# A change to a kernel

A Trainium2 kernel in raw Bass. Each change is traced through the code before it is run; then its result is given, and at the end why.

## The inputs

From the reference program:

~~~python
D_MODEL = 1024
BATCH = 1
SEQ = 256
DEPTH = 2
N_META = 16
HEAD_DIM = 64
A_Q_HEADS = D_MODEL // HEAD_DIM
A_KV_HEADS = A_Q_HEADS // 4
IDX_HEADS = 8
IDX_DIM = 64
B_HEADS = D_MODEL // HEAD_DIM
D_FF = 4 * D_MODEL
BLOCK = 128
TOPK_MAX = 256
ROPE_THETA = 10000.0
EPS = 1e-6
N_A = DEPTH // 2
N_B = DEPTH - N_A
A_Q_W = A_Q_HEADS * HEAD_DIM
A_KV_W = A_KV_HEADS * HEAD_DIM
IDX_Q_W = IDX_HEADS * IDX_DIM
A_SPLITS = (A_Q_W, A_Q_W + A_KV_W, A_Q_W + 2 * A_KV_W,
            A_Q_W + 2 * A_KV_W + IDX_Q_W, A_Q_W + 2 * A_KV_W + IDX_Q_W + IDX_DIM)
A_IN_W = A_SPLITS[-1] + IDX_HEADS
B_W = B_HEADS * HEAD_DIM
KV_IN_W = 2 * B_W + B_HEADS
N_MIXERS = 2
N_CONV_LAYERS = (DEPTH + N_MIXERS - 1) // N_MIXERS
N_ATTN_LAYERS = DEPTH // N_MIXERS
CONV_WIDTH = 3
ATT_HEADS = 8
ATT_HEAD_DIM = D_MODEL // (2 * ATT_HEADS)
Q_BLOCK = 128
PEER_HEADS = 8
PEER_KEYS = 128
PEER_N_EXPERTS = PEER_KEYS * PEER_KEYS
PEER_TOPK = 16
PEER_QK_DIM = 256
PEER_HALF = PEER_QK_DIM // 2
def setup_inputs(seed=0):
    out = dict(first_inputs(seed))
    for name, value in second_inputs(seed + 1).items():
        if name != "x":
            out[name + "_2"] = value
    return out
def setup_inputs(seed=0):
    import zlib
    import numpy as np
    out = dict(_drawn_inputs(seed))
    spreads = {}
    factors = {'a_q_gain': 8.0,
     'a_k_gain': 8.0,
     'kv_norm': 6.09,
     'kv_k_gain': 8.0,
     'b_q_gain': 8.0,
     'attn_subln_g_2': 23.29}
    for name, (base, spread) in spreads.items():
        noise = np.random.default_rng([zlib.crc32(name.encode()), seed]).standard_normal(out[name].shape)
        drawn = base * np.exp(spread * noise) if base else spread * noise
        out[name] = __import__('jax').numpy.asarray(drawn.astype(out[name].dtype))
    for name, factor in factors.items():
        out[name] = (out[name] * factor).astype(out[name].dtype)
    return out
~~~

## The kernel

This version passes the check below. Parts that the changes do not touch are left out, as marked.

~~~python
import math
from contextlib import ExitStack
import numpy as np
import concourse.bass as bass
from concourse import mybir
F32 = mybir.dt.float32
F32R = mybir.dt.float32r
U32 = mybir.dt.uint32
ALU = mybir.AluOpType
ACT = mybir.ActivationFunctionType
AX = mybir.AxisListType
P = 128
D = 1024
KC = D // P
SEQ = 256
N_META = 16
T = SEQ + N_META
FF = 4 * D
HD = 64
HEADS = 16
TILE_N = 512
CPT = TILE_N // P
EPS = 1e-6
LN_EPS = 1e-5
NEG = -1.0e30
# ... lines 26 to 30 left out
A_HEADS = 8
# ... lines 32 to 44 left out
G_W2 = [15, 40]
# ... lines 46 to 48 left out
G_PQ = [56, 68]
N_TILES = 72
VEC = {}
# ... lines 52 to 69 left out
def build(nc, xT_in, w_stream, ada_w, tab_in, vec_in, alibi_in, subkeys, experts, lam_in, subln_in, out):
    ctx = ExitStack()
    with ctx:
        def sb(name, shape, dt=F32):
            return ctx.enter_context(nc.sbuf_tensor(name, shape, dt))
        def sem(name):
            return ctx.enter_context(nc.semaphore(name))
# ... lines 77 to 89 left out
        alibi = sb("alibi", [P, A_HEADS, SEQ])
        adaM = sb("adaM", [P, 4, 24])
        c_silu = sb("c_silu", [P, KC])
# ... lines 93 to 100 left out
        banks = [ctx.enter_context(nc.psum_tensor(f"bank{i}", [P, TILE_N], F32)) for i in range(8)]
# ... lines 102 to 113 left out
                return ap.rearrange(f"p ({' '.join(names)}) -> p {' '.join(names)}",
                                    **{k: s for k, s in zip(names, shape)})
            take.at = at
            return take
# ... lines 118 to 126 stand in the diff
        m = carve(ATT)
        h1l = arena_twin("h1l", [P, 32, T], m.at[0])
        h1T = m(32, T)
        h1h = arena_twin("h1h", [P, 32, T], m.at[0])
# ... lines 131 to 148 left out
        ptA = [m(1, HEADS, N_META), m(2, HEADS, P), m(3, HEADS, P)]
# ... lines 150 to 247 left out
        def vcol(name, i=0, n=1):
            at, _ = VEC[name]
            return vec[:, at + i:at + i + n]
        ident, ones = table("ident"), table("ones")
        causal = table("causal")
        x2 = xT[:, :, N_META:T]
        x_landed, const_landed, alibi_landed = sem("x_landed"), sem("const_landed"), sem("alibi_landed")
        lam_landed = sem("lam_landed")
        sk_landed = sem("sk_landed")
        w_landed = [sem(f"w_landed{s}") for s in range(2)]
        hi_done, lo_done = sem("hi_done"), sem("lo_done")
        hn_hi, hn_split, kv_hi, kv_split = sem("hn_hi"), sem("hn_split"), sem("kv_hi"), sem("kv_split")
        ot_split, h1_hi, h1_split = sem("ot_split"), sem("h1_hi"), sem("h1_split")
        mod_hi, mod_split, zc_hi, zc_split = sem("mod_hi"), sem("mod_split"), sem("zc_hi"), sem("zc_split")
        lin_done = sem("lin_done")
        sq_ready, ss_ready, rt_ready, hn_ready = sem("sq_ready"), sem("ss_ready"), sem("rt_ready"), sem("hn_ready")
        res_done = sem("res_done")
        dve_seq, act_seq, pool_seq = sem("dve_seq"), sem("act_seq"), sem("pool_seq")
        ki_roped, wi_ready, qi_roped, v_ready = sem("ki_roped"), sem("wi_ready"), sem("qi_roped"), sem("v_ready")
        pair_sq, pair_ss, pair_rt, pair_done = sem("pair_sq"), sem("pair_ss"), sem("pair_rt"), sem("pair_done")
        logit_done, logit_relu, logit_used = sem("logit_done"), sem("logit_relu"), sem("logit_used")
        ident_ready = sem("ident_ready")
        s_done, sm_done, nmx_done, exp_done = sem("s_done"), sem("sm_done"), sem("nmx_done"), sem("exp_done")
        p_scaled, pt_done, pt_copied, pt_copied2, pv_done = (
            sem("p_scaled"), sem("pt_done"), sem("pt_copied"), sem("pt_copied2"), sem("pv_done"))
# ... lines 273 to 280 stand in the diff
            sem("xn_ready"), sem("mean_done"), sem("xc_done"), sem("sq2_done"), sem("var_done"), sem("rt2_done"),
            sem("ln_done"))
        hrow_done, hrow_copied, pq_copied, sk_done, sc_copied = (
            sem("hrow_done"), sem("hrow_copied"), sem("pq_copied"), sem("sk_done"), sem("sc_copied"))
        ts_shift, ts_exp, idx_ready, gate_ready = sem("ts_shift"), sem("ts_exp"), sem("idx_ready"), sem("gate_ready")
        g_landed = [sem(f"g_landed{r}") for r in range(RING)]
        slot_used = [sem(f"slot_used{r}") for r in range(RING)]
        dot_done, diag_ready, f_copied, ft_done = (
            sem("dot_done"), sem("diag_ready"), sem("f_copied"), sem("ft_done"))
        d_qk, d_v, d_s, d_smd, d_nm, d_exp, d_ad, d_ptd, d_ptc, d_pvd, d_oc, d_sqd, d_ssd, d_rtd, d_on = (
            sem("d_qk"), sem("d_v"), sem("d_s"), sem("d_smd"), sem("d_nm"), sem("d_exp"), sem("d_ad"), sem("d_ptd"),
            sem("d_ptc"), sem("d_pvd"), sem("d_oc"), sem("d_sqd"), sem("d_ssd"), sem("d_rtd"), sem("d_on"))
        lam_sum, lam_exp = sem("lam_sum"), sem("lam_exp")
        out_done = sem("out_done")
# ... lines 295 to 312 left out
        def _(sp):
# ... lines 314 to 318 left out
            with sp.Fori(1, N_TILES // 2) as p:
# ... lines 320 to 322 left out
            sp.wait_ge(ln_done, 4 * KC)
            sp.dma_start(out, x2).then_inc(out_done, 16)
            sp.wait_ge(out_done, 16)
# ... lines 326 to 361 stand in the diff
                nc.gpsimd.tensor_tensor(wlo[:, g % 2, :, cols], wring[:, g % 2, :, cols], whi[:, :, cols].bitcast(F32),
                                        ALU.subtract).then_inc(lo_done, 1)
            for layer in range(2):
                g0 = G_PQ[layer]
                def gather(s):
# ... lines 367 to 372 left out
                    pool.indirect_dma_start(
                        g_ring[:, r], None, experts[layer],
                        bass.IndirectOffsetOnAxis(idx[:, s // SLOTS, s % SLOTS:s % SLOTS + 1], 0)).then_inc(g_landed[r], 16)
                for c in range(CPT):
                    split_lo(g0 + 1, c)
                pool.wait_ge(hrow_done, 4 * layer + 4)
                for s in range(RING):
                    gather(s)
                    if s % 2:
                        split_lo(g0 + 2, s // 2)
                for c in range(CPT):
                    split_lo(g0 + 3, c)
# ... lines 385 to 387 left out
        def _(pe):
            mm = nc.tensor.matmul
            def parts(hi, lo, n0, n1):
                return lambda kc: (hi[:, kc, n0:n1], lo[:, kc, n0:n1])
            def wparts(g, kc, c0, c1):
                return whi[:, kc, c0:c1], wlo[:, g % 2, kc, c0:c1]
            def mm3(dst, a, b, start, stop):
                mm(dst, a[0], b[0], start=start, stop=False)
                mm(dst, a[0], b[1], start=False, stop=False)
                return mm(dst, a[1], b[0], start=False, stop=stop)
# ... lines 398 to 408 left out
                if inc:
                    last.then_inc(lin_done, inc)
            def after(sem_, n):
# ... lines 412 to 418 stand in the diff
                last.then_inc(ss_ready, 1)
            def attention(layer):
                N = N_QUADS[layer]
                def scores(n):
# ... lines 423 to 426 left out
                    if layer == 0:
                        for half in range(2):
                            for b in range(4):
# ... lines 430 to 432 left out
                                last = mm(banks[b][0:nq, 0:w], qA[g, 2 * x + half, q0:w], kA[g, half, 0:w], start=half == 0,
# ... lines 434 to 436 left out
                    else:
                        for b in range(4):
# ... lines 439 to 441 left out
                            mm(banks[b][0:nq, 0:w], qB[g, 2 * x + b // 2, q0 - N_META:w - N_META], kB[g, 2 * x + b // 2, 0:w],
                               start=True, stop=False)
                        for b in range(4):
                            h = 4 * x + b
                            for part in (cth, ctl):
                                last = mm(banks[b][0:nq, 0:w], negsel_r[0:16, h:h + 1].to_broadcast([16, nq]), part[0:16, 0:w],
# ... lines 448 to 511 left out
            def mlp(layer, n0):
                n = T - n0
                g0 = G_W1[layer]
                rhs = parts(hTh, hTl, n0, T)
                def up(p, s, wait):
                    for c in range(CPT):
                        if wait:
                            pe.wait_ge(relu_done, p * (2 * CPT) + (32 * layer + CPT * (s - 1) + c + 1))
                        pe.wait_ge(lo_done, p * (2 * CPT) + (CPT * (g0 + s) + c + 1))
                        for kc in range(KC):
                            if not wait and c == 0:
                                pe.wait_ge(hn_split, 8 * (1, 3)[layer] + kc + 1)
                            last = mm3(banks[c][:, 0:n], wparts(g0 + s, kc, c * P, (c + 1) * P), rhs(kc), kc == 0,
# ... lines 525 to 528 left out
                with pe.Fori(1, 4) as p:
                    up(p, 0, True)
                    up(p, 1, True)
                for j in range(2):
                    for kb in range(4):
                        g = G_W2[layer] + 4 * j + kb
                        if j == 0:
                            pe.wait_ge(h1_split, 32 * layer + 8 * kb + 8)
                        for c in range(CPT):
# ... lines 538 to 541 left out
                            pe.wait_ge(lo_done, CPT * g + c + 1)
                            for kc in range(KC):
                                last = mm3(banks[c][:, 0:n], wparts(g, kc, c * P, (c + 1) * P),
                                           parts(h1h, h1l, 0, n)(kb * KC + kc), kb == 0 and kc == 0,
# ... lines 546 to 554 stand in the diff
            h_all = parts(hTh, hTl, 0, T)
            chunk(G_KI, 0, banks[0][:, 0:T], h_all, after(hn_split, 0))
            chunk(G_KI, 1, banks[1][:, 0:T], h_all)
            for r in (1, 2):
                q0, nq = ROWS[r]
                rows(G_KI, 2 * P, IDX_HEADS, banks[2][:, 8 * (r - 1):8 * r], parts(hTh, hTl, q0, q0 + nq), 1)
# ... lines 561 to 570 left out
            for r, (q0, nq) in enumerate(ROWS):
                dst = banks[2][0:nq, 0:256] if r == 0 else banks[3][:, 256 * (r - 1):256 * r]
                rows(G_KV, 2 * P, 256, dst, parts(hTh, hTl, q0, q0 + nq), 0 if r == 0 else 1)
            def pair_sums(n):
# ... lines 575 to 577 left out
                mm(banks[4 + n % 2][:, 0:T], table("block32"), sq_pair[:, n % 2, 0], start=True, stop=False)
                mm(banks[4 + n % 2][:, 0:T], table("block32"), sq_pair[:, n % 2, 1], start=False,
# ... lines 580 to 582 left out
            for n in range(2 * IDX_HEADS):
# ... lines 584 to 591 left out
                mm(bank, qiA[g, 2 * (h // 4) + 1, q0:w], kiA[g, 1, 0:w], start=False, stop=True).then_inc(logit_done, 1)
# ... lines 593 to 621 left out
            def chunk_sums(n):
# ... lines 623 to 626 left out
                mm(banks[4 + n % 2][:, 0:w], table("block64"), sq_k[:, n % 2, 0:w], start=True,
                   stop=True).then_inc(pair_ss, 1)
            def normed_chunks(g0, n0, w, rhs):
                for x in range(8):
                    n, g, c = n0 + x, g0 + x // CPT, x % CPT
# ... lines 632 to 636 left out
                chunk_sums(n0 + 7)
# ... lines 638 to 640 left out
            for x in range(2):
                g = G_BV + x
                for half in range(2):
                    c0 = half * TILE_N // 2
                    for r, (q0, nq) in enumerate(ROWS):
                        if x and half == 0:
                            pe.wait_ge(v_ready, 3 + r + 1)
                        rows(g, c0, TILE_N // 2, banks[r][0:nq, c0:c0 + TILE_N // 2], parts(kvh, kvl, q0, q0 + nq),
# ... lines 649 to 651 left out
            normed_chunks(G_BQ, 8, SEQ, parts(hTh, hTl, N_META, T))
            pe.wait_ge(pair_done, 5 + 16)
            pe.wait_ge(c_ready, 1)
            pe.wait_ge(ident_ready, 2)
# ... lines 656 to 664 stand in the diff
                    pe.wait_ge(ada_ready, 4)
                for kc in range(KC):
                    pe.wait_ge(xn_ready, (0, 16, 24, 40)[i] + kc + 1)
                    last = mm(banks[4][:, 0:SEQ], table("ones_mean"), xnT[:, kc], start=kc == 0, stop=kc == KC - 1)
                last.then_inc(mean_done, 1)
                for kc in range(KC):
                    pe.wait_ge(sq2_done, 8 * i + kc + 1)
                    last = mm(banks[5][:, 0:SEQ], table("ones_mean"), sq2T[:, kc], start=kc == 0, stop=kc == KC - 1)
                last.then_inc(var_done, 1)
            def peer_layer(layer):
                def slot(s):
                    t, r = s // SLOTS, s % RING
                    pe.wait_ge(diag_ready, 2 * SLOTS * layer + s + 1)
                    for b in range(2):
                        last = mm(banks[2 * t + b][:, :], diag[:, r], g_ring[:, r, D + b * TILE_N:D + (b + 1) * TILE_N],
# ... lines 680 to 689 left out
                pq_in = parts(hTh, hTl, 0, SEQ)
# ... lines 691 to 765 left out
            def d_scores(n):
                r, h = items_d[n]
                w = (r + 1) * P
                for p in range(2):
# ... lines 770 to 773 left out
                    mm(banks[2 + k % 4][:, 0:w], dq[g, h, r * P:w], dk[g, h, 0:w], start=True, stop=True).then_inc(d_s, 1)
# ... lines 775 to 819 left out
        def _(act):
            af = nc.scalar.activation
            seq = [0]
            def link(ins):
                seq[0] += 1
                ins.then_inc(act_seq, 1)
                act.wait_ge(act_seq, seq[0])
# ... lines 827 to 835 left out
            def hi_parts(dst, src, n0, n1, ready, done, at):
                for kc in range(KC):
                    act.wait_ge(ready, at + kc + 1)
                    nc.scalar.copy(dst[:, kc, n0:n1], src[:, kc, n0:n1]).then_inc(done, 1)
            def norm_squares(i, n0, chunks):
                for kc in chunks:
                    if i:
                        act.wait_ge(res_done, 8 * (i - 1) + kc + 1)
                    af(sqT[:, kc, n0:T], xT[:, kc, n0:T], ACT.Square).then_inc(sq_ready, 1)
# ... lines 845 to 849 left out
            def norm_root(i, n0):
                af(warm[:, :], vcol("eps", 0), ACT.Sqrt)
                act.wait_ge(ss_ready, i + 1)
                af(rt[:, 0, 0:T - n0], banks[4][:, 0:T - n0], ACT.Sqrt, scale=1.0 / D,
                   bias=vcol("eps", 0)).then_inc(rt_ready, 1)
# ... lines 855 to 893 left out
            def relus(layer, n):
                g0 = G_W1[layer]
# ... lines 896 to 899 left out
                def two(p, s, wait):
                    for c in range(CPT):
                        act.wait_ge(lin_done, p * (2 * CPT) + (CPT * (g0 + s) + c + 1))
# ... lines 903 to 924 left out
            af(c_silu[:, :], vcol("c", 0, KC), ACT.Silu).then_inc(silu_done, 1)
# ... lines 926 to 939 left out
            def pair_root(n, w, scale, eps):
# ... lines 941 to 943 left out
                af(rt[:, n % 2, 0:w], banks[4 + (n % 2 if n < 5 else (n - 5) % 2)][:, 0:w], ACT.Sqrt, scale=scale,
                   bias=vcol("eps", eps)).then_inc(pair_rt, 1)
# ... lines 946 to 982 left out
            af(fz[0:16, 0], banks[0][0:16, 0:T], ACT.Identity, bias=vcol("f_bias")[0:16]).then_inc(fz_done, 1)
            link(af(fz[0:16, 2], fz[0:16, 1], ACT.Exp, scale=-1.0))
            af(fz[0:16, 2], fz[0:16, 2], ACT.Ln, bias=ones[0:16, 0:1]).then_inc(fln_done, 1)
# ... lines 986 to 990 left out
            def chunk_roots(g0, n0, w, scale, eps):
                for x in range(8):
                    chunk_square(n0 + x, g0 + x // CPT, x % CPT, w)
                    if x >= 1:
                        pair_root(5 + n0 + x - 1, w, scale, eps)
                    split_hi(g0 + x // CPT + 1, x % CPT)
                pair_root(5 + n0 + 7, w, scale, eps)
# ... lines 998 to 1009 left out
            split_his(G_BOUT + 1)
            last_tile(G_BOUT + 1, 3, N_META)
            norm_root(3, N_META)
# ... lines 1013 to 1018 stand in the diff
                    act.wait_ge(xc_done, 8 * i + kc + 1)
                    af(sq2T[:, kc], xnT[:, kc], ACT.Square).then_inc(sq2_done, 1)
                af(warm[:, :], vcol("eps", 0), ACT.Sqrt)
                act.wait_ge(var_done, i + 1)
                af(rt[:, 0, 0:SEQ], banks[5][:, 0:SEQ], ACT.Sqrt, bias=vcol("eps", 2)).then_inc(rt2_done, 1)
            def peer_layer(layer):
                def gelu(s):
                    r = s % RING
                    act.wait_ge(dot_done, 2 * SLOTS * layer + s + 1)
                    link(af(gel8[:, r:r + 1], act8[:, r:r + 1], ACT.Gelu))
                    if s % PK == 0:
                        act.wait_ge(gate_ready, STEPS * layer + s // PK + 1)
                    link(af(coef8[:, r:r + 1], gel8[:, r:r + 1], ACT.Copy, scale=gate[:, s // SLOTS, s % SLOTS:s % SLOTS + 1]))
# ... lines 1032 to 1143 left out
            for r in range(2):
                act.wait_ge(d_ssd, r + 1)
                af(d_rt[:, r], d_ss[:, r], ACT.Sqrt, scale=1.0 / P, bias=vcol("eps", 2)).then_inc(d_rtd, 1)
# ... lines 1147 to 1158 left out
        def _(dve):
            v = nc.vector
            seq = [0]
            def link(ins):
                seq[0] += 1
                ins.then_inc(dve_seq, 1)
                dve.wait_ge(dve_seq, seq[0])
# ... lines 1166 to 1170 left out
            def split_lo(g, c, p=0):
                dve.wait_ge(hi_done, p * (2 * CPT) + (CPT * g + c + 1))
                cols = slice(c * P, (c + 1) * P)
                v.tensor_tensor(wlo[:, g % 2, :, cols], wring[:, g % 2, :, cols], whi[:, :, cols].bitcast(F32),
                                ALU.subtract).then_inc(lo_done, 1)
            def split_los(g):
                for c in range(CPT):
                    split_lo(g, c)
# ... lines 1179 to 1181 left out
            def norm_scale(i, n0, outs):
                dve.wait_ge(rt_ready, i + 1)
                w = T - n0
                link(v.reciprocal(rinv[:, 0, 0:w], rt[:, 0, 0:w]))
                for dst, hi, lo, name, off, hi_sem, split_sem, at in outs:
                    for c in range(KC + 2):
                        if c < KC:
                            v.scalar_tensor_tensor(dst[:, c, n0:T], xT[:, c, n0:T], vcol(name, off + c), rinv[:, 0, 0:w],
                                                   ALU.mult, ALU.mult).then_inc(hn_ready, 1)
                        if c >= 2:
                            lo_part(lo[:, c - 2, n0:T], dst[:, c - 2, n0:T], hi[:, c - 2, n0:T], hi_sem, at + c - 1, split_sem)
# ... lines 1193 to 1196 left out
            def rope(a, b, out_a, out_b, done):
                cos, sin = table("cos"), table("sin")
                mark(v.tensor_tensor(rope_t[:, 0], a, cos, ALU.mult))
                mark(v.tensor_tensor(rope_t[:, 1], b, sin, ALU.mult))
                mark(v.tensor_tensor(rope_t[:, 2], a, sin, ALU.mult))
                mark(v.tensor_tensor(rope_t[:, 3], b, cos, ALU.mult))
# ... lines 1203 to 1213 stand in the diff
                        v.tensor_tensor(xT[:, k, n0:T], banks[c][:, 0:T - n0], xT[:, k, n0:T], ALU.add).then_inc(res_done, 1)
                        split_lo(g + 1, c)
            def select_round(r):
                w = sum(ROWS[r])
                s = scoreA[:, r - 1, 0:w]
                link(v.max(top8, s))
                link(v.match_replace(s, top8, s, GONE))
            def keys_selected(r):
                w = sum(ROWS[r])
                s = scoreA[:, r - 1, 0:w]
                link(v.tensor_scalar(maskA[:, r - 1, 0:w], s, GONE / 2, NEG, ALU.is_gt, ALU.mult))
# ... lines 1225 to 1230 stand in the diff
                    w = q0 + nq
                    at = quad_no(layer, n)
                    if layer == 0 and r:
# ... lines 1234 to 1236 left out
                    else:
                        bias = causal[0:nq, T - P:(T - P + N_META)]
                    for b in range(4):
                        dve.wait_ge(s_done, 4 * at + b + 1)
                        v.tensor_tensor_reduce(att_sm[layer][0:nq, n % 2, b, 0:w], banks[b][0:nq, 0:w], bias, 1.0, -3.0e38,
                                               ALU.add, ALU.max, att_mx[0:nq, n % 2, b:b + 1]).then_inc(sm_done, 1)
                    dve.wait_ge(sm_done, 4 * at + 4)
                    v.tensor_scalar(att_nmx[0:nq, n % 2], att_mx[0:nq, n % 2],
                                    -(HD ** -0.5) if layer == 0 else -1.0, None, ALU.mult).then_inc(nmx_done, 1)
# ... lines 1246 to 1256 left out
                def scaled(n):
# ... lines 1258 to 1261 left out
                    link(v.reciprocal(att_rs[0:nq, n % 2], att_sum[0:nq, n % 2]))
                    for b in range(4):
                        p = att_p[layer][0:nq, n % 3, b, 0:w]
                        v.tensor_scalar(p, p, att_rs[0:nq, n % 2, b:b + 1], None, ALU.mult).then_inc(p_scaled, 1)
# ... lines 1266 to 1275 left out
                for n in range(N + 3):
                    if n < N:
                        masked(n)
                    if 1 <= n < N + 1:
# ... lines 1280 to 1285 stand in the diff
                        select_round(2)
                        if n == 6:
                            select_round(2)
                            keys_selected(2)
            def squares(layer, n):
                g0 = G_W1[layer]
                def hidden(p, m):
                    return h1T[:, bass.ds(p * (2 * CPT) + m, 1), 0:n].rearrange("p a n -> p (a n)")
                def hidden_lo(p, m):
                    at = bass.ds(p * (2 * CPT) + m, 1)
                    flat = lambda a: a[:, at, 0:n].rearrange("p a n -> p (a n)")
                    lo_part(flat(h1l), hidden(p, m), flat(h1h), h1_hi, p * (2 * CPT) + (32 * layer + m + 1), h1_split)
                def two(p, s, before):
                    for c in range(CPT):
                        m = CPT * s + c
                        dve.wait_ge(relu_done, p * (2 * CPT) + (32 * layer + m + 1))
                        v.tensor_tensor(hidden(p, m), relu_buf[:, c, 0:n], relu_buf[:, c, 0:n], ALU.mult).then_inc(h1_done, 1)
                        split_lo(g0 + s + 1, c, p)
# ... lines 1304 to 1307 left out
                with dve.Fori(1, 4) as p:
# ... lines 1309 to 1314 left out
            split_los(0)
# ... lines 1316 to 1318 left out
            split_los(1)
            for j in range(2):
# ... lines 1321 to 1324 left out
                    dve.wait_ge(qi_roped, 1)
                rope(banks[2 * j][:, 0:T], banks[2 * j + 1][:, 0:T], qiA[:, 2 * j], qiA[:, 2 * j + 1], qi_roped)
                split_lo(2, 2 * j)
# ... lines 1328 to 1334 stand in the diff
                link(v.reciprocal(rinv[:, 1], rt[:, n % 2]))
                mark(v.scalar_tensor_tensor(pairn[:, 0], banks[b][:, 0:T], vcol(gain, 0), rinv[:, 1], ALU.mult, ALU.mult))
                link(v.scalar_tensor_tensor(pairn[:, 1], banks[b + 1][:, 0:T], vcol(gain, 1), rinv[:, 1], ALU.mult, ALU.mult))
# ... lines 1338 to 1340 left out
            split_los(3)
            pair_norm(0, 0, "gain_k", kA[:, 0], kA[:, 1])
            dve.wait_ge(wi_ready, 1)
            for n in range(2 * IDX_HEADS):
# ... lines 1345 to 1350 left out
                v.scalar_tensor_tensor(scoreA[:, r - 1, 0:w], reluA[:, n % 2, 0:w], wiA[:, 8 * (r - 1) + h:8 * (r - 1) + h + 1],
                                       before, ALU.mult, ALU.add).then_inc(logit_used, 1)
            dve.wait_ge(logit_used, 2 * IDX_HEADS)
            for n in range(1, 5):
                if n < 3:
                    split_lo(4, 2 * n - 2)
                    split_lo(4, 2 * n - 1)
                pair_norm(n, Q_BANK[n - 1], "gain_q", qA[:, 2 * n - 2], qA[:, 2 * n - 1])
                if n == 2:
                    for _ in range(TOPK // 8):
# ... lines 1361 to 1372 stand in the diff
            dve.wait_ge(fz_done, 1)
            link(v.tensor_scalar(fz[0:16, 3], fz[0:16, 0], 0.0, None, ALU.min))
            dve.wait_ge(fln_done, 1)
            link(v.tensor_tensor(fz[0:16, 3], fz[0:16, 3], fz[0:16, 2], ALU.subtract))
            link(v.tensor_tensor_scan(cT[0:16], ones[0:16, 0:T], fz[0:16, 3], 0.0, ALU.mult, ALU.add))
            link(v.tensor_copy(cth[0:16], cT[0:16]))
            v.tensor_tensor(ctl[0:16], cT[0:16], cth[0:16].bitcast(F32), ALU.subtract).then_inc(c_ready, 1)
            def chunk_norms(g0, n0, w, gain, dst):
                for x in range(8):
                    n = 5 + n0 + x
                    split_lo(g0 + x // CPT + 1, x % CPT)
                    dve.wait_ge(pair_rt, n + 1)
                    dve.wait_ge(pair_done, n)
                    link(v.reciprocal(rinv[:, 1, 0:w], rt[:, n % 2, 0:w]))
                    v.scalar_tensor_tensor(dst[:, x], banks[x % CPT][:, 0:w], vcol(gain), rinv[:, 1, 0:w], ALU.mult,
                                           ALU.mult).then_inc(pair_done, 1)
            chunk_norms(G_BK, 0, T, "gain_bk", kB)
            split_los(G_BV + 1)
            split_los(G_BV + 2)
# ... lines 1392 to 1402 stand in the diff
            def modulate_lo(i, dst, c):
                lo_part(hTl[:, c, 0:SEQ], dst[:, c, 0:SEQ], hTh[:, c, 0:SEQ], mod_hi, 8 * i + c + 1, mod_split)
            def layer_norm(i, dst=None):
# ... lines 1406 to 1410 left out
                link(v.reciprocal(rinv[:, 0, 0:SEQ], rt[:, 0, 0:SEQ]))
                dve.wait_ge(xc_done, 8 * i + 8)
                scaled = []
                for n in range(KC + 4):
                    if n < KC:
                        mark(v.scalar_tensor_tensor(xnT[:, n], xnT[:, n], vcol("ln_g", 8 * i + n), rinv[:, 0, 0:SEQ], ALU.mult,
                                                    ALU.mult))
                        scaled.append(seq[0])
                    if 1 <= n < KC + 1:
                        c = n - 1
                        dve.wait_ge(dve_seq, scaled[c])
                        v.tensor_scalar(x2[:, c], xnT[:, c], vcol("ln_b", 8 * i + c), None, ALU.add).then_inc(ln_done, 1)
# ... lines 1423 to 1428 left out
            def mixer_residual(i, g0):
                link(v.tensor_scalar(xaT, x2, ALPHA, None, ALU.mult))
                for k in range(KC):
                    dve.wait_ge(lin_done, CPT * g0 + k + 1)
                    v.scalar_tensor_tensor(xnT[:, k], banks[k % CPT][:, 0:SEQ], adaM[:, i, 16 + k:17 + k], xaT[:, k],
                                           ALU.mult, ALU.add).then_inc(xn_ready, 1)
# ... lines 1435 to 1481 left out
            def gate_shift(n):
                top = ts_[:, n // PEER_HEADS, n % PEER_HEADS, 0:1]
                v.tensor_scalar(gmax[:, n % 2:n % 2 + 1], top, -1.0, None, ALU.mult).then_inc(ts_shift, 1)
            def gate_norm(layer, n):
# ... lines 1486 to 1488 left out
                v.tensor_scalar(gate[:, t, h * PK:(h + 1) * PK], gexp[:, n % 2], ginv, None, ALU.mult).then_inc(gate_ready, 1)
            def peer_layer(layer):
# ... lines 1491 to 1513 left out
                for n in range(STEPS):
# ... lines 1515 to 1519 left out
                    if n == 2:
                        dve.wait_ge(lin_done, CPT * (G_PQ[layer] + 4))
                        v.tensor_scalar(xa2, x2, ALPHA, None, ALU.mult).then_inc(xa_ready, 1)
                        if G_PQ[layer] + 4 < N_TILES:
                            split_los(G_PQ[layer] + 4)
# ... lines 1525 to 1529 left out
                for t in range(2):
                    for k in range(KC):
                        dve.wait_ge(ft_done, 4 * layer + 2 * t + k // 4 + 1)
                        v.scalar_tensor_tensor(xnT[:, k, t * P:(t + 1) * P],
                                               banks[4 + 2 * t + k // 4][:, (k % 4) * P:(k % 4 + 1) * P],
                                               adaM[:, i, 16 + k:17 + k], xa2[:, k, t * P:(t + 1) * P], ALU.mult,
                                               ALU.add).then_inc(xn_ready, 1)
            for n in range(KC + 2):
                if n < KC:
                    dve.wait_ge(res_done, 24 + n + 1)
# ... lines 1540 to 1545 stand in the diff
            for g in range(G_CONV + 1, G_CONV + 5):
                split_los(g)
            dve.wait_ge(conv_copied, 16)
            tap_done = {}
            for n in range(KC + 6):
                if n < KC:
                    dve.wait_ge(lin_done, CPT * G_CONV + 16 + n + 1)
                    v.tensor_tensor(zT[:, n, 2:SEQ + 2], banks[n % CPT][:, 0:SEQ], gcT[:, n], ALU.mult).then_inc(conv_z, 1)
                    split_lo(G_CONV + 5 + n // CPT, n % CPT)
                for tap in range(3):
# ... lines 1556 to 1558 left out
                    src, w = zT[:, c, tap:tap + SEQ], vcol("conv_w", 8 * tap + c)
                    if tap == 0:
                        dve.wait_ge(conv_z, c + 1)
                        mark(v.tensor_scalar(zcT[:, c], src, w, None, ALU.mult))
                    else:
                        dve.wait_ge(dve_seq, tap_done[c])
                        mark(v.scalar_tensor_tensor(zcT[:, c], src, w, zcT[:, c], ALU.mult, ALU.add))
                    tap_done[c] = seq[0]
                c = n - 4
                if 0 <= c < KC:
                    dve.wait_ge(dve_seq, tap_done[c])
                    v.tensor_tensor(zcT[:, c], zcT[:, c], gbT[:, c], ALU.mult).then_inc(conv_ready, 1)
# ... lines 1571 to 1580 left out
            v.tensor_reduce(lsum, lprod, AX.X, ALU.add).then_inc(lam_sum, 1)
# ... lines 1582 to 1589 left out
            for n in range(N + 2):
                if n < N:
                    r, h = items_d[n]
                    w = (r + 1) * P
                    for p in range(2):
# ... lines 1595 to 1598 left out
                        v.tensor_tensor_reduce(d_sm[:, k % 4, 0:w], banks[2 + k % 4][:, 0:w], alibi[:, h, SEQ - w:SEQ],
                                               HD ** -0.5, -3.0e38, ALU.add, ALU.max, d_mx[:, k:k + 1]).then_inc(d_smd, 1)
                        dve.wait_ge(d_smd, k + 1)
                        v.tensor_scalar(d_nmx[:, k:k + 1], d_mx[:, k:k + 1], -1.0, None, ALU.mult).then_inc(d_nm, 1)
                if 1 <= n < N + 1:
# ... lines 1604 to 1613 left out
                    v.scalar_tensor_tensor(d_a[:, x % 2, 0:w], d_p[:, (k + 1) % 4, 0:w], d_lr[:, k:k + 1], d_a0[:, x % 2, 0:w],
                                           ALU.mult, ALU.add).then_inc(d_ad, 1)
            heads = lambda a: a.rearrange("p (h e) -> p h e", h=A_HEADS)
            for r in range(2):
                dve.wait_ge(d_sqd, r + 1)
                v.tensor_reduce(d_ss[:, r], heads(d_o2[:, r]), AX.X, ALU.add).then_inc(d_ssd, 1)
            for r in range(2):
# ... lines 1621 to 1624 left out
                v.tensor_tensor(heads(d_o2[:, r]), heads(d_o[:, r]),
                                sublns.unsqueeze(1).to_broadcast([P, A_HEADS, P]), ALU.mult).then_inc(d_on, 1)
# ... lines 1627 to 1639 left out
def _constants():
# ... lines 1641 to 1660 left out
    alibi = np.stack([np.where(dist >= 0, -s * dist * np.float32(HD ** 0.5), NEG) for s in slopes], 1).astype(np.float32)
    return tab, alibi
def kernel(**inputs):
# ... lines 1664 to 1669 left out
    def halves(w, heads):
        w = w.reshape(D, -1, 2, HD // 2)[:, heads]
        return [w[:, :, s].reshape(D, -1) for s in (0, 1)]
    def pad(*parts):
        w = np.concatenate(parts, axis=1)
        return np.concatenate([w, np.zeros((D, TILE_N - w.shape[1]), f32)], axis=1) if w.shape[1] < TILE_N else w
    kv_w = i["kv_w"]
    mats = [
# ... lines 1678 to 1682 left out
        pad(kv_w[:, 2 * D:]), kv_w[:, :D], kv_w[:, D:2 * D], i["b_w_q"][0], i["b_w_out"][0],
        i["mlp_w1"][1], i["mlp_w2"][1],
        i["conv_w_in_2"][0], i["conv_w_out_2"][0], i["peer_w_q_2"][0],
        i["attn_w_qkv_2"][0], i["attn_w_o_2"][0], i["peer_w_q_2"][1],
# ... lines 1687 to 1693 stand in the diff
        vec[:a.shape[0], at:at + n] = a
    for name in ("attn_norm", "mlp_norm", "kv_norm"):
        put(name, _chunked(i[name]))
    put("ln_g", _chunked(i["ln_g_2"]))
    put("ln_b", _chunked(i["ln_b_2"]))
    put("ada_b", _chunked(i["ada_b_2"]))
    for name, src in (("gain_q", "a_q_gain"), ("gain_k", "a_k_gain")):
        put(name, np.tile(i[src][0].reshape(2, 32).T, (4, 1)))
# ... lines 1702 to 1707 left out
    tab, alibi = _constants()
    tokens = np.concatenate([i["meta_tokens"], i["x"][0]], axis=0)
    arrays = {
        "xT_in": tokens.T.reshape(KC, P, T).transpose(1, 0, 2),
        "w_stream": w_stream,
        "ada_w": ada_w,
        "tab_in": tab,
        "vec_in": vec,
        "alibi_in": alibi,
# ... lines 1717 to 1730 left out
~~~

## The check

Each version is built for the chip and then run in the instruction-level simulator with its race detector on. The run must end, and the outputs must be finite and agree with the reference within bounds. A version can fail by a data race, a semaphore race, a deadlock, NaN or inf, wrong values, a read of memory that it has not written, or a refusal by the build. The simulator fills memory that was never written with NaN and refuses most reads of bytes that still belong to an earlier tile.

## Change 1, to the kernel above

~~~diff
--- before.py
+++ after.py
@@ -118,9 +118,8 @@
         def arena_twin(name, shape, start):
             return twin(name, shape, arena_at + 4 * start)
         first = carve(0)
-        ada_acc = first(24, P)
-        ada_ring = first(2, KC, P)
-        ada_prod = first(KC, P)
+        ada_acc = first(2, 3, D)
+        ada_ring = [first(D), *(alibi[:, 4 * x:4 * x + 4].rearrange("p a q -> p (a q)") for x in range(2))]
         FIRST = first.at[0]
         sqT = first(KC, T)
         ATT = first.at[0]
@@ -273,8 +272,8 @@
         ot_done, ot_copied = sem("ot_done"), sem("ot_copied")
         relu_done, h1_done = sem("relu_done"), sem("h1_done")
         fz_done, fln_done, c_ready = sem("fz_done"), sem("fln_done"), sem("c_ready")
-        ada_landed = [sem(f"ada_landed{s}") for s in range(2)]
-        silu_done, ada_summed, ada_red, ada_ready = sem("silu_done"), sem("ada_summed"), sem("ada_red"), sem("ada_ready")
+        ada_landed = [sem(f"ada_landed{s}") for s in range(3)]
+        silu_done, ada_used, ada_red, ada_ready = sem("silu_done"), sem("ada_used"), sem("ada_red"), sem("ada_ready")
         mod_ready, xa_ready = sem("mod_ready"), sem("xa_ready")
         conv_copied, conv_z, conv_ready = sem("conv_copied"), sem("conv_z"), sem("conv_ready")
         xn_ready, mean_done, xc_done, sq2_done, var_done, rt2_done, ln_done = (
@@ -326,36 +325,10 @@
         @block.gpsimd
         def _(pool):
             pool.wait_ge(w_landed[1], 16)
-            for s in range(2):
-                pool.dma_start(ada_ring[:, s], ada_w[s]).then_inc(ada_landed[s], 16)
-            pool.wait_ge(silu_done, 1)
-            def ada_chunk(b, p, s, load):
-                n = 2 * p + (24 * b + s)
-                pool.wait_ge(ada_landed[s], 16 * p + (16 * 12 * b + 16))
-                nc.gpsimd.tensor_tensor(ada_prod, ada_ring[:, s], c_silu[:, :].unsqueeze(2).to_broadcast([P, KC, P]),
-                                        ALU.mult).then_inc(pool_seq, 1)
-                pool.wait_ge(pool_seq, 4 * n + 1)
-                if load:
-                    pool.dma_start(ada_ring[:, s], ada_w[n + 2]).then_inc(ada_landed[s], 16)
-                nc.gpsimd.tensor_tensor(ada_prod[:, 0:4], ada_prod[:, 0:4], ada_prod[:, 4:8],
-                                        ALU.add).then_inc(pool_seq, 1)
-                pool.wait_ge(pool_seq, 4 * n + 2)
-                nc.gpsimd.tensor_tensor(ada_prod[:, 0:2], ada_prod[:, 0:2], ada_prod[:, 2:4],
-                                        ALU.add).then_inc(pool_seq, 1)
-                pool.wait_ge(pool_seq, 4 * n + 3)
-                nc.gpsimd.tensor_tensor(ada_acc[:, bass.ds(2 * p + s, 1)].rearrange("p a n -> p (a n)"), ada_prod[:, 0],
-                                        ada_prod[:, 1], ALU.add).then_inc(pool_seq, 1)
-                pool.wait_ge(pool_seq, 4 * n + 4)
-            for b in range(4):
-                if b:
-                    pool.wait_ge(ada_red, b)
-                with pool.Fori(0, 12 if b < 3 else 11) as p:
-                    for s in range(2):
-                        ada_chunk(b, p, s, True)
-                if b == 3:
-                    for s in range(2):
-                        ada_chunk(b, 11, s, False)
-                pool.sem_inc(ada_summed, 1)
+            for n in range(96):
+                if n >= 3:
+                    pool.wait_ge(ada_used, n - 2)
+                pool.dma_start(ada_ring[n % 3], ada_w[n]).then_inc(ada_landed[n % 3], 16)
             def split_lo(g, c):
                 pool.wait_ge(hi_done, CPT * g + c + 1)
                 cols = slice(c * P, (c + 1) * P)
@@ -412,7 +385,7 @@
                 return lambda kc: pe.wait_ge(sem_, n + kc + 1)
             def norm_sums(i, n0):
                 if i:
-                    pe.wait_ge(ada_ready, i)
+                    pe.wait_ge(ada_ready, min(i, 2))
                 for kc in range(KC):
                     pe.wait_ge(sq_ready, 8 * i + kc + 1)
                     last = mm(banks[4][:, 0:T - n0], ones[:, 0:P], sqT[:, kc, n0:T], start=kc == 0, stop=kc == KC - 1)
@@ -546,9 +519,10 @@
                                            kb == 3 and kc == KC - 1)
                             last.then_inc(lin_done, 1)
             def ada_reduce(b):
-                pe.wait_ge(ada_summed, b + 1)
+                pe.wait_ge(ada_used, 24 * (b + 1))
                 for n in range(24):
-                    last = mm(banks[5][:, n:n + 1], ada_acc[:, n], ones[:, 0:1], start=True, stop=True)
+                    last = mm(banks[5 + b // 3][:, n:n + 1], ada_acc[:, b % 2, n // 8, n % 8 * P:(n % 8 + 1) * P],
+                              ones[:, 0:1], start=True, stop=True)
                 last.then_inc(ada_red, 1)
             pe.wait_ge(const_landed, 32)
             norm_sums(0, 0)
@@ -656,9 +630,9 @@
             attention(1)
             pe.wait_ge(ot_split, 14)
             out_proj(G_BOUT, SEQ, parts(hTh, hTl, N_META, T), 16)
-            ada_reduce(2)
             norm_sums(3, N_META)
             mlp(1, N_META)
+            ada_reduce(2)
             ada_reduce(3)
             def layer_norm(i):
                 if i == 0:
@@ -1013,6 +987,7 @@
             hi_parts(hTh, hT, N_META, T, hn_ready, hn_hi, 32)
             relus(1, SEQ)
             split_his(G_W2[1] + 8)
+            act.wait_ge(ada_used, 96)
             act.dma_start(alibi[:, :, :], alibi_in).then_inc(alibi_landed, 16)
             def layer_norm(i):
                 for kc in range(KC):
@@ -1203,11 +1178,30 @@
                 settle()
                 mark(v.tensor_tensor(out_a, rope_t[:, 0], rope_t[:, 1], ALU.subtract))
                 v.tensor_tensor(out_b, rope_t[:, 2], rope_t[:, 3], ALU.add).then_inc(done, 1)
-            def residual(g0, n0, last_of_tile):
+            ada_at = [0]
+            def ada_part():
+                n = ada_at[0]
+                ada_at[0] += 1
+                b, kc, third = n // 24, n // 3 % KC, n % 3
+                acc, w = ada_acc[:, b % 2, third], c_silu[:, kc:kc + 1]
+                dve.wait_ge(ada_landed[n % 3], 16 * (n // 3 + 1))
+                if kc == 0:
+                    if b >= 2:
+                        dve.wait_ge(ada_red, b - 1)
+                    v.tensor_scalar(acc, ada_ring[n % 3], w, None, ALU.mult).then_inc(ada_used, 1)
+                else:
+                    dve.wait_ge(ada_used, n - 2)
+                    v.scalar_tensor_tensor(acc, ada_ring[n % 3], w, acc, ALU.mult, ALU.add).then_inc(ada_used, 1)
+            def residual(g0, n0, last_of_tile, beside=0):
                 for x in range(2):
                     for g in range(g0 + x * last_of_tile, g0 + (x + 1) * last_of_tile - 1):
-                        split_los(g + 1)
+                        for c in range(CPT):
+                            split_lo(g + 1, c)
+                            if c < beside:
+                                ada_part()
                     for c in range(CPT):
+                        if c and c <= beside:
+                            ada_part()
                         g = g0 + x * last_of_tile + last_of_tile - 1
                         dve.wait_ge(lin_done, CPT * g + c + 1)
                         k = CPT * x + c
@@ -1225,6 +1219,7 @@
                 link(v.tensor_tensor(maskA[:, r - 1, 0:w], maskA[:, r - 1, 0:w], causal[:, T - w:T], ALU.add))
             def attention(layer):
                 N = N_QUADS[layer]
+                parts = ((0, 0, 0, 0, 2, 2, 2, 3, 3, 3, 3, 3, 3, 0, 0), (2, 2, 2, 2, 2, 2, 2, 2, 1, 1, 0))[layer]
                 def masked(n):
                     r, x = quads[layer][n]
                     q0, nq = ROWS[r]
@@ -1280,6 +1275,8 @@
                         scaled(n - 1)
                     if 2 <= n < N + 2:
                         turned(n - 2)
+                    for _ in range(parts[n]):
+                        ada_part()
                     if n >= 3:
                         out_lo(n - 3)
                     if layer == 0 and n < 7:
@@ -1328,7 +1325,7 @@
                 split_lo(2, 2 * j + 1)
             def ada_add(b):
                 dve.wait_ge(ada_red, b + 1)
-                link(v.tensor_tensor(adaM[:, b], banks[5][:, 0:24], vcol("ada_b", 24 * b, 24), ALU.add))
+                link(v.tensor_tensor(adaM[:, b], banks[5 + b // 3][:, 0:24], vcol("ada_b", 24 * b, 24), ALU.add))
                 v.tensor_scalar(adaM[:, b, 8:24], adaM[:, b, 8:24], 1.0, None, ALU.add).then_inc(ada_ready, 1)
             def pair_norm(n, b, gain, out_a, out_b):
                 dve.wait_ge(pair_rt, n + 1)
@@ -1361,12 +1358,13 @@
                         select_round(1)
                     keys_selected(1)
             split_los(5)
+            dve.wait_ge(silu_done, 1)
             attention(0)
             residual(G_AOUT, 0, 1)
             ada_add(0)
             norm_scale(1, 0, [(hT, hTh, hTl, "mlp_norm", 0, hn_hi, hn_split, 8)])
             squares(0, T)
-            residual(G_W2[0], 0, 4)
+            residual(G_W2[0], 0, 4, 3)
             ada_add(1)
             norm_scale(2, 0, [(kvT, kvh, kvl, "kv_norm", 0, kv_hi, kv_split, 0), (hT, hTh, hTl, "attn_norm", 8, hn_hi, hn_split, 16)])
             split_los(G_BK)
@@ -1392,11 +1390,10 @@
             chunk_norms(G_BQ, 8, SEQ, "gain_bq", qB)
             attention(1)
             residual(G_BOUT, N_META, 1)
-            ada_add(2)
             norm_scale(3, N_META, [(hT, hTh, hTl, "mlp_norm", 8, hn_hi, hn_split, 24)])
             squares(1, SEQ)
-            residual(G_W2[1], N_META, 4)
-            dve.wait_ge(ada_ready, 3)
+            residual(G_W2[1], N_META, 4, 4)
+            dve.wait_ge(ada_ready, 1)
             def modulate_chunk(i, dst, c):
                 v.tensor_scalar(dst[:, c, 0:SEQ], x2[:, c], adaM[:, i, 8 + c:9 + c], adaM[:, i, c:c + 1], ALU.mult,
                                 ALU.add).then_inc(mod_ready, 1)
@@ -1540,6 +1537,7 @@
                     modulate_chunk(0, hT, n)
                 if n >= 2:
                     modulate_lo(0, hT, n - 2)
+            ada_add(2)
             ada_add(3)
             dve.wait_ge(ada_ready, 4)
             link(v.memset(zT[:, :, 0:2], 0.0))
@@ -1687,7 +1685,7 @@
     ]
     w_stream = np.concatenate([_tiles(w) for w in mats])
     assert w_stream.shape[0] == N_TILES
-    ada_w = i["ada_w_2"].reshape(4, KC, P, 24, P).transpose(0, 3, 2, 1, 4).reshape(96, P, KC, P)
+    ada_w = i["ada_w_2"].reshape(4, KC, P, 3, D).transpose(0, 1, 3, 2, 4).reshape(96, P, D)
     vec = np.zeros((P, N_VEC), f32)
     def put(name, a):
         at, n = VEC[name]
~~~

### Trace

1. Hunks in order.
- Arena: `ada_acc` becomes (2,3,D), `ada_ring` becomes three [P,1024] views (one arena, two `alibi`), and `ada_prod` goes.
- Semaphores: `ada_landed` goes from 2 to 3, and `ada_summed` is replaced by `ada_used`.
- Pool: the arithmetic loop is replaced by 96 DMAs.
- PE: `norm_sums` waits `min(i, 2)`. `ada_reduce` uses new slices and bank `5 + b // 3`. `ada_reduce(2)` moves behind `mlp(1)`.
- ACT: `ada_used` 96 is awaited before the alibi load.
- DVE: `ada_part` is added in `residual` and `attention`. `ada_add` takes the new bank, `silu_done` is awaited, `ada_add(2)` moves, and the wait before modulation drops from 3 to 1.
- Host: `ada_w` gets the layout (96,P,D).

2. Arena words. Before: 24·128 + 2·8·128 + 8·128 = 3072 + 2048 + 1024 = 6144. After: 2·3·1024 + 1024 = 7168. The growth is 1024 words, 4 KiB per partition. `FIRST`, `sqT` and `ATT` derive from `first.at[0]` and move together. The arena size and the other allocations are left out, so no total can be formed. The two `alibi` views are heads 0-3 and 4-7, 4·256 = 1024 words each, disjoint and in bounds.

3. Are exactly 96 parts run? `attention(0)`: 4 zeros, 2·3, 3·6, two zeros gives 24, with 15 entries for `range(N + 3)`, fitting N = 12 (three rows, four quads). `residual(G_W2[0], 0, 4, 3)`: per x, three tiles × 3 plus c = 1,2,3 gives 12, so 24; running total 48. `attention(1)`: 8·2 + 1 + 1 = 18 with 11 entries, N = 8; total 66. `residual(G_W2[1], ..., 4, 4)`: per x, 3·4 + 3 = 15, so 30; total 96. The two plain residuals have `beside=0`. The count meets the 96 DMAs.

4. Ring reuse. Pool: `pool.wait_ge(ada_used, n - 2)` from n = 3. At n = 3 it waits 1, part 0 complete, slot 0 free. At n = 50 it waits 48, parts 0-47, and slot 2 was last read by part 47. At n = 95 it waits 93, and slot 2 was read by part 92. DVE waits `16 * (n // 3 + 1)` on the slot's own semaphore: part 0 waits 16, part 50 waits 272, part 95 waits 512. Only one DMA per slot is in flight, so partial increments cannot mix. The Trainium skill page on DMA asks for one semaphore per in-flight slot; this has it.

5. Accumulator dependence on DVE. The vector engine page says the DRAIN after every DVE op does not make a same-engine read-after-write safe. Part n reads `acc` written by n-3, and `dve.wait_ge(ada_used, n - 2)` covers it: part 3 waits 1, part 95 waits 93. At kc = 0 no old value is read. For b = 2, n = 48..50 wait `ada_red` 1, so half 0 has been read by `ada_reduce(0)`. For b = 3, n = 72..74 wait 2, so half 1 is free. `ada_add(0)` and `ada_add(1)` already passed those values earlier on DVE, so no cycle arises.

6. Indexing. The host gives n = 24b + 3kc + third, holding rows kc·128+p and columns third·1024+j. The code decodes `n // 24, n // 3 % KC, n % 3`. n = 0 is (0,0,0); n = 50 is (2,0,2); n = 95 is (3,7,2). The scalar is `c_silu[:, kc:kc + 1]`. The reduce column n takes third n//8 and offset (n%8)·128, which is column n·128: n = 9 gives 1024+128 = 1152 = 9·128. The result matches the old 24-column order.

7. Operand legality. `tensor_scalar` and `scalar_tensor_tensor` take [P,1024] fp32 SBUF tensors and a [P,1] pointer, forms the kernel uses elsewhere. `c_silu` is written by ACT, and DVE waits `silu_done` 1 before `attention(0)`. The in-place output equals in1 exactly, with no shifted overlap.

8. Does `ada_reduce` see finished sums? `24 * (b + 1)` gives 24, 48, 72, 96; DVE is its only incrementer and the kc = 7 parts are the last three of each 24. The sites of `ada_reduce(0)` and `(1)` are left out. `ada_add(0)` after the A residual and `norm_sums(1)` waiting `ada_ready` 1 put the first before `norm_sums(1)`; 24 is reached inside `attention(0)`. The second must precede `norm_sums(2)`; the 48th part stands before the wait for the last W2 chunk. A site behind `mlp(0)` is consistent; nothing printed contradicts it.

9. Tail cycle? PE finishes `mlp(1)`, then waits 72 and 96. DVE's part 96 precedes the c = 3, x = 1 wait and needs only landed data, earlier `lin_done` values and `hi_done` up to tile 48. ACT performs `split_his(G_W2[1] + 8)`, tile 48, before its wait of 96. Pool's DMA 95 needs 93. No participant needs ACT's later work, so the chain moves.

10. PSUM. `ada_reduce(2)` fills bank 5 and `ada_reduce(3)` bank 6. Could PE write while DVE reads? `ada_add(2)` waits `ada_red` 3, and PE is then at most in bank 6 or in the conv chunks. Could bank 5 be overwritten? PE's `layer_norm(0)` waits `ada_ready` 4 before banks 4 and 5. The conv destinations are partly left out; the printed DVE reads use `banks[n % CPT]`, 0-3, and `mlp` uses 0-3. The last earlier readers of bank 6 belong to attention(1), before `ot_split` and the output projection. For `norm_sums(3)`, the dropped wait of 3 guarded bank 5, which that call does not write; bank 4 is ordered through `sq_ready`, `res_done` and `lin_done`.

11. Moved adds. Modulation 0 reads `adaM[:, 0]`, and `dve.wait_ge(ada_ready, 1)` covers its writer. Groups 2 and 3 are complete at the retained `dve.wait_ge(ada_ready, 4)`, ahead of mixer and PEER uses. The zT memset stays behind that wait, and any arena reuse of `ada_acc` likely follows both reduces too.

12. `alibi` as ring. The real load is issued after `act.wait_ge(ada_used, 96)`: all DVE reads are complete, and each Pool DMA had landed before its read. Readers of real alibi come in differential attention. No printed line gives it an earlier owner.

13. Weighing. Counts, layout, slots and the tail order close. The riskiest new access is the alibi load over two live ring slots, closed by `act.wait_ge(ada_used, 96)`. What remains open is the 4 KiB of space and the unseen sites of the first two reduces. The forecast is that the check is met.

Verdict before the run: it passes the check (chance of passing: 82 in 100).

### Result

The version passed the check.

## Why change 1 passed

A near version deadlocked:

~~~text
DeadlockException: Deadlock detected!
simulate(): machine quiescent with 56 timeline(s) still parked — deadlock:
  core 0 I-13549: parked on SemWait { wait: SyncWait { sync_type: semaphore, id: 161, ant_name: Some("ada_used"), wait_mode: sem_ge_imm, wait_value: Some(96), wait_reg: None }, receive_overhead_ns: 4 }
  core 0 I-19467: parked on SemWait { wait: SyncWait { sync_type: semaphore, id: 116, ant_name: Some("mod_hi"), wait_mode: sem_ge_imm, wait_value: Some(1), wait_reg: None }, receive_overhead_ns: 7 }
[cut]
~~~

From that version to this one:

~~~diff
--- before.py
+++ after.py
@@ -1220,5 +1220,5 @@
             def attention(layer):
                 N = N_QUADS[layer]
-                parts = ((0, 0, 0, 0, 2, 2, 2, 3, 3, 3, 3, 3, 3, 0, 0), (2, 2, 2, 2, 2, 2, 2, 2, 0, 0, 0))[layer]
+                parts = ((0, 0, 0, 0, 2, 2, 2, 3, 3, 3, 3, 3, 3, 0, 0), (2, 2, 2, 2, 2, 2, 2, 2, 1, 1, 0))[layer]
                 def masked(n):
                     r, x = quads[layer][n]
~~~

The schedule spreads 96 `ada_part()` calls by hand over DVE code, and three places on other engines assume that total: Pool's `for n in range(96)`, ACT's `act.wait_ge(ada_used, 96)`, and `ada_reduce(3)`, which waits `24 * (b + 1)` = 96. In the passing version `attention(0)` gives 24, `residual(G_W2[0], 0, 4, 3)` 24, `attention(1)` 18 and `residual(G_W2[1], N_META, 4, 4)` 30: 96.

The deciding line is the `parts` tuple, whose second row is `(2, 2, 2, 2, 2, 2, 2, 2, 1, 1, 0)`. The near version ends it `0, 0, 0`, so `attention(1)` gives 16 and the total is 94. No other printed line increments `ada_used`. The message shows instruction I-13549 parked on `ada_used` with `wait_value: Some(96)`. It names no engine; likely this is ACT's or PE's wait. I-19467, parked on `mod_hi` at 1, is likely DVE in `modulate_lo(0, hT, 0)`, held because ACT never gets past its wait to make the `mod_hi` parts.

The rule comes from the code, and the message confirms it: a `wait_ge` is met only if the increments that can be made without passing it reach its value. The order also holds: part 96 precedes the last `lin_done` wait of that residual, and the `hi_done` values of tile 48 that DVE needs up to there come from `split_his(G_W2[1] + 8)`, before ACT's wait, so it needs nothing that follows ACT's wait.

The trace in hindsight. The forecast was right. Step 3 decided it, with the count 24, 24, 18, 30 = 96; step 9 added that nothing before part 96 needs ACT's or PE's later work. Recounted: growth 7168 − 6144 = 1024 words, landing values 272 and 512 for parts 50 and 95, and Pool's wait of 93 for its last load.

Steps 2, 8, 10, 11 and 12 rested partly on left-out lines: the arena size, the sites of `ada_reduce(0)` and `ada_reduce(1)`, the conv bank destinations, the later owners of the words of `ada_acc`, and other users of `alibi`. The pass settles for the checker that the build has the space, that those sites cause no deadlock, and that no race was found there. Behaviour on a chip is not run.

To carry over. When a loop's work is spread by a hand-written table over another engine's schedule, add up every call over all sites and compare the sum with each fixed wait on its semaphore, then check for each of those waits that the calls up to its value need nothing behind it.
